# A change to a kernel

A Trainium2 kernel in raw Bass. Each change is traced through the code before it is run; then its result is given, and at the end why.

## The inputs

From the reference program:

~~~python
D_MODEL = 1024
BATCH = 1
SEQ = 512
DEPTH = 2
D_MIX = D_MODEL
MLA_HEADS = 4
MLA_NOPE = 128
MLA_ROPE = 64
MLA_V = 128
MLA_Q_RANK = 256
MLA_KV_RANK = 128
MLA_WIDTH = MLA_HEADS * MLA_V
ROPE_BASE = 10000.0
Q_BLOCK = 128
RWKV_WIDTH = D_MIX - MLA_WIDTH
RWKV_HEAD = 64
RWKV_HEADS = RWKV_WIDTH // RWKV_HEAD
DECAY_LORA = 64
AAA_LORA = 64
GATE_LORA = 128
GN_EPS = 64e-5
D_FF = 2816
CONV_W = 3
EPS = 1e-6
MLA_SIZES = (MLA_Q_RANK, MLA_KV_RANK, MLA_ROPE)
RWKV_SIZES = (RWKV_WIDTH, RWKV_WIDTH, RWKV_WIDTH, DECAY_LORA, DECAY_LORA, AAA_LORA, AAA_LORA, GATE_LORA)
MLA_IN = MLA_Q_RANK + MLA_KV_RANK + MLA_ROPE
RWKV_IN = 3 * RWKV_WIDTH + 2 * DECAY_LORA + 2 * AAA_LORA + GATE_LORA
D_IN = MLA_IN + RWKV_IN
kernel_name = 'hybrid_mla_rwkv7_convffn_adaln_encoder'
~~~

The reference program's inputs, by name, type and shape:

~~~text
x: float32 [1, 512, 1024]
c: float32 [1, 1024]
positions: int32 [1, 512]
ada_w: float32 [2, 1024, 6144]
ada_b: float32 [2, 6144]
w_in: float32 [2, 1024, 2368]
mla_q_norm: float32 [2, 256]
mla_w_uq: float32 [2, 256, 768]
mla_kv_norm: float32 [2, 128]
mla_w_ukv: float32 [2, 128, 1024]
mla_out_norm: float32 [2, 512]
rwkv_mu: float32 [2, 2, 1920]
rwkv_w0: float32 [2, 2, 512]
rwkv_w2: float32 [2, 2, 64, 512]
rwkv_a0: float32 [2, 2, 512]
rwkv_a2: float32 [2, 2, 64, 512]
rwkv_g2: float32 [2, 128, 512]
rwkv_k_k: float32 [2, 512]
rwkv_k_a: float32 [2, 512]
rwkv_r_k: float32 [2, 8, 64]
rwkv_gn_g: float32 [2, 512]
rwkv_gn_b: float32 [2, 512]
w_out: float32 [2, 1024, 1024]
ffn_w_up: float32 [2, 1024, 5632]
ffn_conv_w: float32 [2, 3, 2816]
ffn_conv_b: float32 [2, 2816]
ffn_w_down: float32 [2, 2816, 1024]
final_norm: float32 [1024]
~~~

## The kernel

This version passes the check below. Parts that the changes do not touch are left out, as marked.

~~~python
import numpy as np
import concourse.bass as bass
from concourse import mybir
from contextlib import ExitStack
F32 = mybir.dt.float32
F32R = mybir.dt.float32r
I32 = mybir.dt.int32
ALU = mybir.AluOpType
ACT = mybir.ActivationFunctionType
AX = mybir.AxisListType
P = 128
DM, SEQ, DEPTH = 1024, 512, 2
# ... lines 13 to 17 left out
RB = RW // P
C = 64
NCH = SEQ // C
NM = 4 * NCH
# ... lines 22 to 26 left out
NPROJ = 19
NTILE = NPROJ + KD
# ... lines 29 to 45 left out
class Steps:
    def __init__(self, sem, names):
        self.sem, self.names, self.turn = sem, names, 0
        self.index = {n: i for i, n in enumerate(names)}
        assert len(self.index) == len(names)
    def one(self, name):
        assert self.names[self.turn % len(self.names)] == name, (name, self.names[self.turn % len(self.names)])
        self.turn += 1
        return 1
    def at(self, name, rnd):
        return (rnd + 1) * len(self.names) + (self.index[name] + 1)
    def before(self, name, rnd):
        return rnd * len(self.names) + (self.index[name] + 1)
def trunk(nc, x, c, pos, cst, prm, tiles, mlp, ada, mlaw, lora, out):
    ctx = ExitStack()
    with ctx:
# ... lines 62 to 67 left out
        def steps(name, names):
            return Steps(ctx.enter_context(nc.semaphore(name)), names)
# ... lines 70 to 94 left out
        WORK, WORK_R = two_names("work", 24224)
# ... lines 96 to 104 left out
        at = lambda t, b: t[:, bass.ds(b * SEQ, SEQ)]
# ... lines 106 to 142 left out
        RAW = view(WORK, 4096, 4, SEQ)
# ... lines 144 to 162 left out
        XT = [view(WORK, 10240 + 1024 * p, 2, NCH, C) for p in range(2)]
        XD = view(WORK, 12288, NM, 32)
# ... lines 165 to 167 left out
        LT = WORK[:, 17440:17568]
        XC = WORK[:, 17568:17696]
        XR = WORK[:, 17696:17952]
# ... lines 171 to 207 left out
        spl_a = steps("spl_a", [f"t{k}" for k in range(3)])
        spl_q = steps("spl_q", [f"t{k}" for k in range(3)])
# ... lines 210 to 212 left out
        msp_q = steps("msp_q", ["l0"])
# ... lines 214 to 217 left out
        in_a = steps("in_a", ["raw0", "raw1", "raw2", "raw3", "xw", "xa", "txw", "xg", "txg"])
        in_v = steps("in_v", ["xw1", "xw2", "xa1", "xa2", "xg1", "xg2", "sxg"])
        rkv_a = steps("rkv_a", ["r", "k", "v"])
        rkv_v = steps("rkv_v", ["r1", "r2", "k1", "k2", "v1", "v2"])
        sta_p = steps("sta_p", [f"s{i}" for i in range(7)] + ["perm"])
        sta_a = steps("sta_a", [f"sq{i}" for i in range(7)] + [f"{w}{i}" for w in ("ln", "rs") for i in range(6)])
        sta_v = steps("sta_v", [f"kk{b}" for b in range(4)] + ["kp1", "kp2", "kp3", "kpm0", "kpm1", "qn0", "qn1", "kvn"]
                      + [f"kkn{b}" for b in range(4)])
        att_a = ["qA", "qB", "qp"]
        att_v = ["kA", "kB", "v0", "v1", "rp1", "rp2", "rp3"]
        att_p = ["qA", "qB", "qp", "kA", "kB", "v0", "v1", "perm"]
        for i in range(10):
            if i < 8:
                att_p.append(f"sc{i}")
                att_v += [f"mx{i}", f"nm{i}"]
                att_a.append(f"ex{i}")
            if 1 <= i < 9:
                att_v += [f"rc{i - 1}", f"pn{i - 1}"]
            if i >= 2:
                att_p.append(f"tr{i - 2}")
                att_a.append(f"pt{i - 2}")
            if i in (6, 9):
                att_p.append(f"pv{i // 9}")
            if i in (7, 9):
                att_v.append(f"o{i // 9}")
        att_a, att_v, att_p = steps("att_a", att_a), steps("att_v", att_v), steps("att_p", att_p)
        on_a = steps("on_a", [f"sq{i}" for i in range(4)] + ["ln", "rs"])
        on_p = steps("on_p", [f"s{i}" for i in range(4)])
        on_v = steps("on_v", [f"y{i}" for i in range(4)])
        D2, H2 = range(2), range(2)
        ear_p = steps("ear_p", ["W0", "W1", "A0", "A1"])
        ear_a = steps("ear_a", ["W0", "W1", "l0", "l1", "A0", "A1"])
        pre_a = steps("pre_a", ["Pp0", "Pi0", "Pp1", "Pi1", "f0", "f1"])
        vr_a = steps("vr_a", ["vr"])
        pre_v = steps("pre_v", ["cw0", "cw1"] + [f"{n}{d}" for d in D2 for n in ("z", "zf", "r", "em", "bb", "b")]
                      + [f"{n}{d}" for d in D2 for n in ("kd", "k")])
# ... lines 254 to 263 stand in the diff
        sc_a = steps("sc_a", ["T0", "R0", "SA0", "T1"] + [n for s in range(1, NCH) for n in [f"R{s}"] + ([f"T{s + 1}"] if s < NCH - 1 else []) + [f"SA{s}"]])
        sc_v = steps("sc_v", ["G0", "G1"] + [n for s in range(NCH - 1) for n in [f"S{s}"] + ([f"G{s + 2}"] if s < NCH - 2 else [])])
        tl_p, tl_a = steps("tl_p", ["cen", "GV", "gate"]), steps("tl_a", ["y", "sq", "cp", "ln", "rs"])
        tl_v = steps("tl_v", ["g1", "g2", "gt"])
        lane_v = sem("lane_v")
        up_p = steps("up_p", ["g0", "v0", "g1", "v1"])
        up_a = steps("up_a", ["cv0", "th0", "cv1", "th1"])
        up_v = steps("up_v", [f"{n}{q}" for q in range(2) for n in ("c1", "c2", "s", "a")])
        dnw_p = steps("dnw_p", ["w"])
        down_p = steps("down_p", [f"m{m}" for m in range(KD)])
        passed = {"sp": sem("sp_passed"), "pe": sem("pe_passed"), "dve": sem("dve_passed"), "pool": sem("pool_passed")}
        def settle(eng, name):
            eng.sem_inc(passed[name], 1)
        def credit(eng, mine):
            for s in mine:
                eng.sem_inc(s.sem, len(s.names))
        block = ctx.enter_context(nc.Block())
        @block.sync
        def _(sp):
            sp.dma_start(CACT, c.partition_broadcast(P)).then_inc(c_in, 16)
            for j in range(4):
                sp.dma_start(ADA0[j], ada[j]).then_inc(ada0_in[0], 16)
            sp.dma_start(CST[:, :], cst).then_inc(const_in, 16)
            sp.dma_start(X[:, :].rearrange("p (k t) -> p k t", k=KD), x).then_inc(x_in, 16)
            for j in range(4, 16):
                sp.dma_start(ADA0[j], ada[j]).then_inc(ada0_in[j // 4], 16)
            sp.dma_start(PR[:, :], prm[0]).then_inc(prm_in, 16)
            for s in range(3):
                sp.dma_start(ring[s], tiles[s]).then_inc(ring_in[s], 16)
            sp.dma_start(POS_IN.bitcast(I32), pos.partition_broadcast(P)).then_inc(pos_in, 16)
            def load_tile(l, t):
                sp.wait_ge(tile_done.sem, l * NTILE + t + (3 + 1))
                sp.dma_start(ring[t % 3], tiles[l * NTILE + t + 3]).then_inc(ring_in[t % 3], 16)
            def load_ada(n):
# ... lines 298 to 307 left out
            for l in range(DEPTH):
                if l:
                    sp.wait_ge(up_v.sem, up_v.before("a1", l * (NF // 2)))
# ... lines 311 to 323 left out
                for b in range(RB):
                    for i in range(3):
                        sp.wait_ge(tile_done.sem, l * NTILE + b * 3 + (7 + i + 4))
                        sp.dma_start(ring[(7 + i) % 3], tiles[l * NTILE + b * 3 + (7 + i + 3)]).then_inc(
# ... lines 328 to 332 left out
                for hp in range(HEADS // 2):
                    sp.wait_ge(att_p.sem, att_p.before("v1", l * 2 + hp))
# ... lines 335 to 343 left out
                sp.wait_ge(up_v.sem, up_v.before("a1", l * (NF // 2)))
                sp.dma_start(l_rw, lora[l]).then_inc(lora_in, 16)
                sp.wait_ge(tl_v.sem, tl_v.at("gt", l * RB + RB - 1))
                for t in range(NPROJ, NPROJ + 2):
# ... lines 348 to 350 left out
                for t in range(NPROJ + 2, NTILE - 3):
# ... lines 352 to 354 left out
                for t in range(NTILE - 3, NTILE):
# ... lines 356 to 389 left out
            for s in range(3):
                sp.wait_ge(ring_in[s], 16 * (DEPTH * NTILE // 3 + 1))
# ... lines 392 to 398 left out
        def _(pe):
            credit(pe, [tile_done, nrm_p, sta_p, att_p, on_p, ear_p, bon_p, tri_p, lev_p, sc_p, tl_p, up_p, dnw_p, down_p])
# ... lines 401 to 406 left out
            def own(s, ins, name):
                ins.then_inc(s.sem, s.one(name))
# ... lines 409 to 437 left out
            def rwkv_level(it, b, scan, early):
# ... lines 439 to 442 left out
                for d in D2:
                    for m in range(16 * d, 16 * d + 16):
                        last = pe.transpose(PS[1 + d][0:32, (m % 16) * 32:(m % 16) * 32 + 32], XD[0:32, m, :], ident[0:32, 0:32])
# ... lines 446 to 448 left out
                pe.wait_ge(lev_a.sem, lev_a.at("X1", it))
# ... lines 450 to 458 left out
                pe.wait_ge(lev_a.sem, lev_a.at("T1", it))
                for d in D2:
                    for c in range(NCH):
                        for e in range(2):
                            m = mi(d, e, c)
                            ins = mm(PS[1 + e][64 * e:64 * e + 32, (d * NCH + c) * 32:(d * NCH + c) * 32 + 32], X0T[32:64, m, :],
                                     XD[32:64, m, :], start=True, stop=True)
# ... lines 466 to 471 left out
            def scan_gram(it, s):
# ... lines 473 to 475 left out
                else:
                    pe.wait_ge(sc_v.sem, sc_v.before(f"G{NCH - 1}", it))
# ... lines 478 to 483 left out
            def scan_tokens(it, b, s):
                p = it % 2
                if s:
                    pe.wait_ge(sc_a.sem, sc_a.at(f"T{s - 1}", it))
                else:
                    pe.wait_ge(sc_a.sem, sc_a.before(f"T{NCH - 1}", it))
                    pe.wait_ge(vr_a.sem, vr_a.at("vr", it))
                for d in D2:
                    pe.transpose(PS[7][:, d * P:(d + 1) * P], BK[p][d][:, s, :, :].rearrange("p a t -> p (a t)"), ident)
                o = (V0 + b) * SEQ + C * (s - 1)
                pe.transpose(PS[7][:, 2 * P:3 * P], MIX[:, o:o + P], ident)
                own(sc_p, pe.transpose(PS[7][:, 3 * P:4 * P], VBR[p][:, C * s:C * s + P], ident), f"K{s}")
            def scan_values(it, s):
                pe.wait_ge(sc_v.sem, sc_v.at(f"G{s}", it))
                pe.wait_ge(sc_a.sem, sc_a.at(f"T{s}", it))
                for d, e in pairs:
                    last = mm(corner(PS[0], d, e), GR[s % 3][:, e, d, 0:C], TV[s % 2][:, 1, d, e * C:(e + 1) * C],
                              start=(d == 0), stop=(s == 0), skip_group_check=True)
                own(sc_p, last, f"L{s}")
            def natural(s, d):
                c = s if d == 0 else NCH - 1 - s
                return slice(c * C, (c + 1) * C)
            def scan_state(it, s):
                cur = SM[s % 2]
                pe.wait_ge(sc_v.sem, sc_v.at(f"S{s - 1}", it))
                for d, e in pairs:
                    rows = slice(64 * e, 64 * e + 64)
                    last = mm(corner(PS[0], d, e), ZR[it % 2][d][rows, s, 0, :], cur[rows, d, :], start=False, stop=True, skip_group_check=True)
                own(sc_p, last, f"R{s}")
                for d, e in pairs:
                    rows = slice(64 * e, 64 * e + 64)
                    mm(PS[2][rows, natural(s, d)], cur[rows, d, :], ZR[it % 2][d][rows, s, 1, :], start=False, stop=False, skip_group_check=True)
                if s < NCH - 1:
                    mm(PS[1][:, 2 * P:3 * P], ident, cur.rearrange("p d v -> p (d v)"), start=True, stop=False, skip_group_check=True)
# ... lines 518 to 524 stand in the diff
                    last = mm(corner(PS[1], d, e), XT[it % 2][rows, d, s, :], RHS[rows, d, :], start=(s in (0, NCH - 1) and d == 0), stop=True,
                              skip_group_check=True)
                own(sc_p, last, f"SA{s}")
            def scan_update(it, s):
                pe.wait_ge(sc_a.sem, sc_a.at(f"SA{s}", it))
                t = TV[s % 2]
                if s < NCH - 1:
                    for d, e in pairs:
                        last = mm(corner(PS[1][:, 2 * P:3 * P], d, e), t[:, 0, d, e * C:(e + 1) * C], t[:, 1, d, e * C:(e + 1) * C],
                                  start=False, stop=True, skip_group_check=True)
                    own(sc_p, last, f"S{s}")
                if s == 0:
                    pe.wait_ge(tl_a.sem, tl_a.before("y", it))
                for d, e in pairs:
                    last = mm(PS[2][64 * e:64 * e + 64, natural(s, d)], t[:, 1, d, e * C:(e + 1) * C], GR[s % 3][:, e, d, C:2 * C],
                              start=(s == 0 and d == 0), stop=(s == NCH - 1), skip_group_check=True)
                return last
            def tail_centre(it):
                pe.wait_ge(tl_a.sem, tl_a.at("y", it))
                pe.wait_ge(tl_v.sem, tl_v.before("gt", it))
                own(tl_p, mm(PS[5][:, :], centre, YS, start=True, stop=True), "cen")
            def tail_variance(it):
                pe.wait_ge(tl_a.sem, tl_a.at("sq", it))
                own(tl_p, mm(PS[6][:, :], head_ones, YQ, start=True, stop=True), "GV")
            def tail_gate(it, b):
                pe.wait_ge(tl_a.sem, tl_a.at("ln", it))
                own(tl_p, mm(PS[6][:, :], l_rw[:, b, 2, :], mix(XG), start=True, stop=True), "gate")
            def rwkv_round(l, cur, nxt):
                it, new, old = l * RB + cur, l * RB + nxt, l * RB + cur - 1
                scan, build, trail, early = cur >= 0, nxt < RB, cur > 0, nxt + 1 < RB
                for s in range(NCH):
                    if scan:
                        if s:
                            scan_state(it, s)
# ... lines 559 to 593 left out
                if build:
# ... lines 595 to 597 left out
                    pe.wait_ge(inv_v.sem, inv_v.at("x161", new))
# ... lines 599 to 611 left out
            def project(l, t, bank, part):
                pe.wait_ge(spl_q.sem, l * NTILE + t + (1 + 3))
# ... lines 614 to 616 left out
            def out_start(l, m, first, last):
                if first == 0:
                    pe.wait_ge(spl_q.sem, l * NTILE + NPROJ + m + (1 + 3))
                pe.wait_ge(y_v.sem, y_v.at(f"y{last - 1}", l))
                products(NPROJ + m, OUT_BANK[m], yhk, ylk, first, last)
            for l in range(DEPTH):
                norm_sums(2 * l)
                pe.wait_ge(spl_q.sem, l * NTILE + 2 + 3)
# ... lines 625 to 632 left out
                for b in range(RB):
                    for i in range(3):
                        t, bank = 7 + i, 4 + i
                        pe.wait_ge(spl_q.sem, l * NTILE + b * 3 + (t + 1 + 3))
                        pe.wait_ge(in_v.sem, in_v.at(("xw2", "xa2", "xg2")[i], l))
                        pe.wait_ge(rkv_v.sem, rkv_v.before(("r2", "k2", "v2")[i], l * RB + b))
# ... lines 639 to 648 left out
                for hp in range(HEADS // 2):
# ... lines 650 to 655 left out
                    pe.wait_ge(att_v.sem, att_v.before("o1", it))
                    pe.wait_ge(att_a.sem, att_a.before("pt7", it))
# ... lines 658 to 722 left out
                for m in range(2, KD):
                    pe.wait_ge(spl_q.sem, l * NTILE + NPROJ + m + (1 + 3))
                    if m >= 4:
                        pe.wait_ge(x_ready.sem, x_ready.at(f"x{m - 4}", 2 * l + 1))
                    products(NPROJ + m, OUT_BANK[m % 4], yhk, ylk, 0, KD)
# ... lines 728 to 730 left out
                def up_tile(i, q):
                    pe.wait_ge(up_v.sem, up_v.before(f"a{q}", l * (NF // 2) + i))
                    for half, part in enumerate((msp_q, msp_v)):
# ... lines 734 to 738 left out
                pe.wait_ge(up_v.sem, up_v.before("a0", l * (NF // 2)))
                pe.wait_ge(msp_q.sem, msp_q.at("l0", l * NMLP))
# ... lines 741 to 751 left out
                def down_tile(w, q, first, final):
                    for j, part in enumerate((msp_q, msp_v)):
# ... lines 754 to 773 left out
        def _(act):
            credit(act, [pro_a, nrm_a, in_a, rkv_a, sta_a, att_a, on_a, ear_a, pre_a, vr_a, tri_a, inv_a, lev_a, sc_a, tl_a, up_a, spl_a, y_a, msp_a, act_a])
# ... lines 776 to 786 left out
            def split_tile(l, t):
                act.wait_ge(ring_in[t % 3], (l * (NTILE // 3) + (t // 3 + 1)) * 16)
                F(ring_h[t % 3], ring[t % 3], ACT.Identity).then_inc(spl_a.sem, spl_a.one(f"t{t % 3}"))
            def split_half(q, half):
                F(MW_H[q][:, half], MW_IN[q][:, half], ACT.Identity).then_inc(msp_a.sem, msp_a.one(f"h{half}"))
# ... lines 792 to 800 left out
            def norm(n, h=True, first=0, last_but_one=lambda: None, second_half=lambda: None, before_rows=lambda: None):
# ... lines 802 to 815 left out
                for k in range(KD):
                    act.wait_ge(nrm_v.sem, nrm_v.at(f"t{k}", n))
                    F(hhk(k), hk(k), ACT.Identity, bias=MOD[:, h + k:h + k + 1]).then_inc(nrm_a.sem, nrm_a.one(f"h{k}"))
            def own(s, ins, name):
                ins.then_inc(s.sem, s.one(name))
            def early_decay(it, b):
                act.wait_ge(bon_p.sem, bon_p.before("BON", it))
# ... lines 823 to 825 left out
            def early_shift(it):
                for d in D2:
                    act.wait_ge(ear_a.sem, ear_a.at(f"W{d}", it))
                    own(ear_a, F(LW[d], LW[d], ACT.Identity, bias=ones[:, 0:1]), f"l{d}")
            def early_rate(it, b):
                for d in D2:
                    act.wait_ge(ear_p.sem, ear_p.at(f"A{d}", it))
                    own(ear_a, F(AA[d], facing(PS[5 + d][:, :], d), ACT.Tanh, bias=col(DR, b + DRV["a0h"] + 4 * d), scale=0.5), f"A{d}")
            def grown(it, d):
                act.wait_ge(pre_v.sem, pre_v.at(f"cw{d}", it))
                own(pre_a, F(PP[d], CW[d], ACT.Exp, scale=DECAY / 2), f"Pp{d}")
            def shrunk(it, d):
                act.wait_ge(pre_v.sem, pre_v.at(f"cw{d}", it))
                own(pre_a, F(PI[d], CW[d], ACT.Exp, scale=-DECAY / 2), f"Pi{d}")
            def factor(it, b, d):
                act.wait_ge(ear_a.sem, ear_a.at("A1", it))
                own(pre_a, F(LW[d], AA[d], ACT.Identity, bias=col(DR, b + DRV["ka_c"]), scale=col(DR, b + DRV["ka_h"])), f"f{d}")
            def backward_values(it, b):
                act.wait_ge(sc_p.sem, sc_p.before(f"K{NCH - 1}", max(it - 1, 0)))
                own(vr_a, F(VBR[it % 2][:, C:C + SEQ], mix(V0 + b)[:, ::-1], ACT.Identity), "vr")
            def triangle(it, d):
                act.wait_ge(tri_p.sem, tri_p.at(f"B{d}", it))
                for e in range(2):
                    m = mi(d, e, 0)
                    own(tri_a, F(LB[0:64, m:m + NCH, :], PS[5 + e][0:64, :].rearrange("p (c t) -> p c t", c=NCH), ACT.Identity),
                        f"B{d}{e}")
            sixteen_of = lambda parts, o: XL[parts, o:o + 512].rearrange("p (c r) -> p c r", r=32)[:, :, 0:16]
            lower, upper = slice(0, 64), slice(64, 128)
            def inverse_rows(it):
                act.wait_ge(inv_v.sem, inv_v.at("in", it))
                own(inv_a, F(LL[upper, 512:1024].rearrange("p (a j) -> p a j", j=32)[:, :, 0:16],
                             LL[lower, 512:1024].rearrange("p (a j) -> p a j", j=32)[:, :, 0:16], ACT.Identity), "low")
            def inverse_second(it):
                act.wait_ge(inv_v.sem, inv_v.at("x8", it))
# ... lines 860 to 875 stand in the diff
                scan_state(it, 0)
                if early:
                    triangle(it + 1, 0)
                for e in range(2):
                    act.wait_ge(lev_p.sem, lev_p.at(f"Z{e}", it))
                    rows = slice(64 * e, 64 * e + 32)
                    own(lev_a, F(XT[it % 2][rows, :, :, 32:64], PS[1 + e][rows, :].rearrange("p (d c t) -> p d c t", d=2, c=NCH), ACT.Identity), f"Z{e}")
            def scan_ring(it, s):
                act.wait_ge(sc_p.sem, sc_p.at(f"K{s}", it))
                own(sc_a, F(TV[s % 2].rearrange("p u d x -> p (u d x)"), PS[7][:, :], ACT.Identity), f"T{s}")
            def scan_state(it, s):
                act.wait_ge(sc_p.sem, sc_p.at(f"R{s}" if s else "L0", it))
                own(sc_a, F(RHS.rearrange("p d v -> p (d v)"), PS[0][:, 0:P], ACT.Identity), f"R{s}")
            def scan_solve(it, s):
                act.wait_ge(sc_p.sem, sc_p.at(f"SA{s}", it))
                for e in range(2):
                    rows = slice(64 * e, 64 * e + 64)
                    last = F(TV[s % 2][0:64, 1, :, e * C:(e + 1) * C], PS[1][rows, 0:P].rearrange("p (d v) -> p d v", d=2), ACT.Identity)
                own(sc_a, last, f"SA{s}")
            def tail_take(it):
                act.wait_ge(sc_p.sem, sc_p.at("Y", it))
                act.wait_ge(tl_p.sem, tl_p.before("cen", it))
                own(tl_a, F(YS, PS[2][:, :], ACT.Identity), "y")
            def tail_square(it):
                logs_next()
                act.wait_ge(tl_p.sem, tl_p.at("cen", it))
                own(tl_a, F(YQ, PS[5][:, :], ACT.Square), "sq")
                own(tl_a, F(mix(R0 + it % RB), PS[5][:, :], ACT.Identity), "cp")
            def y_head(l, k):
                F(yhk(k), yk(k), ACT.Identity).then_inc(y_a.sem, y_a.one(f"y{k}"))
            def tail_log(it):
                act.wait_ge(tl_p.sem, tl_p.at("GV", it))
                own(tl_a, F(YQ, PS[6][:, :], ACT.Ln, bias=k_gneps, scale=1.0 / 64), "ln")
# ... lines 909 to 961 left out
            def scaled(bank, dst, j):
                return F(dst, PS[bank][:, :], ACT.Identity, scale=col(DR, DRV["mu_c"] + j))
            for l in range(DEPTH):
# ... lines 965 to 973 left out
                for j in range(4):
                    split_tile(l, j + 2)
                    act.wait_ge(tile_done.sem, l * NTILE + (j + 1 + 3))
                    F(RAW[:, j, :], PS[j][:, :], ACT.Identity).then_inc(in_a.sem, in_a.one(f"raw{j}"))
                if l == 0:
                    trig()
                for j, name in enumerate(("xw", "xa", "xg")):
                    split_tile(l, j + 6)
                    act.wait_ge(tile_done.sem, l * NTILE + (4 + j + 1 + 3))
# ... lines 983 to 989 left out
                for b in range(RB):
                    for i, name in enumerate("rkv"):
                        s = (9 + i) % 3
                        act.wait_ge(ring_in[s], (l * (NTILE // 3) + b + ((9 + i) // 3 + 1)) * 16)
                        F(ring_h[s], ring[s], ACT.Identity).then_inc(spl_a.sem, spl_a.one(f"t{s}"))
                        act.wait_ge(tile_done.sem, l * NTILE + b * 3 + (7 + i + 1 + 3))
                        scaled(4 + i, MIX[:, bass.ds(b * SEQ + 4 * i * SEQ, SEQ)], b * 3 + (3 + i)).then_inc(rkv_a.sem, rkv_a.one(name))
                logs_next()
                for i in range(7):
                    if i >= 2:
                        act.wait_ge(sta_p.sem, sta_p.at(f"s{i - 2}", l))
                    if i < 3:
                        if i == 0:
                            act.wait_ge(in_a.sem, in_a.at("txg", l))
                        src = RAW[:, i, :]
                    else:
                        act.wait_ge(sta_v.sem, sta_v.at(f"kk{i - 3}", l))
                        src = mix(KK0 + i - 3)
                    F(sq[i % 2], src, ACT.Square).then_inc(sta_a.sem, sta_a.one(f"sq{i}"))
# ... lines 1009 to 1015 left out
                for hp in range(HEADS // 2):
                    it = l * 2 + hp
                    act.wait_ge(sta_v.sem, sta_v.at("kkn3", l))
                    act.wait_ge(att_p.sem, att_p.before("pv1", it))
                    for j, (name, dst) in enumerate((("qA", QN[:, 0, :]), ("qB", QN[:, 1, :]), ("qp", QPR))):
                        act.wait_ge(att_p.sem, att_p.at(name, it))
                        F(dst, PS[j][:, :], ACT.Identity, scale=SCALE).then_inc(att_a.sem, att_a.one(name))
                    for i in range(10):
# ... lines 1024 to 1029 left out
                        if i >= 2:
# ... lines 1031 to 1033 left out
                            F(PTb[e][:, :, qb * P:(qb + 1) * P], PS[2 + j % 2][:, :].rearrange("p (a b) -> p a b", a=4),
                              ACT.Identity).then_inc(att_a.sem, att_a.one(f"pt{j}"))
# ... lines 1036 to 1066 left out
                for t in range(NPROJ + 2, NTILE):
                    if t >= NPROJ + 4:
                        square(2 * l + 1, t - NPROJ - 4)
                    split_tile(l, t)
                def first_half():
                    act.wait_ge(tile_done.sem, (l + 1) * NTILE + 3)
# ... lines 1073 to 1075 left out
                with act.Fori(0, NF // 2) as i:
                    it = l * (NF // 2) + i
                    for q in range(2):
# ... lines 1079 to 1083 left out
                        act.wait_ge(up_v.sem, up_v.before(f"s{q}", it))
                        F(CV[q], PS[2 * q][:, :], ACT.Identity, bias=col(PR, i * 2 + (PRM["conv_b"] + q)),
                          scale=col(PR, i * 2 + (PRM["conv_w"] + NF + q))).then_inc(up_a.sem, up_a.one(f"cv{q}"))
                        act.wait_ge(up_v.sem, up_v.at(f"c2{q}", it))
                        act.wait_ge(up_v.sem, up_v.before(f"a{q}", it))
                        F(TH[q], CV[q], ACT.Tanh, scale=0.5).then_inc(up_a.sem, up_a.one(f"th{q}"))
                def split_acts(w, q):
                    for j in range(2):
                        F(ACT_H[q][:, j, :], MIX[:, bass.ds(w * (2 * SEQ) + j * SEQ, SEQ)], ACT.Identity).then_inc(
# ... lines 1093 to 1108 left out
        def _(dve):
            credit(dve, [x_ready, ada_done, pro_v, nrm_v, lay_v, in_v, rkv_v, sta_v, att_v, on_v, pre_v, bon_v, inv_v, sc_v, tl_v, up_v, y_v, msp_v, act_v])
# ... lines 1111 to 1168 left out
            def lanes_ready():
                dve.memset(XL[:, :], 0.0).then_inc(lane_v, 1)
                dve.wait_ge(lane_v, 1)
                dve.tensor_copy(XL[:, :].rearrange("p (a x) -> p a x", x=33)[:, :, 0], ones[:, 0:32]).then_inc(lane_v, 1)
                for p in range(2):
                    dve.memset(VBR[p][:, 0:C], 0.0).then_inc(lane_v, 1)
            def own(s, ins, name):
                ins.then_inc(s.sem, s.one(name))
# ... lines 1177 to 1237 left out
            def inverse_16_first(it):
                dve.wait_ge(inv_v.sem, inv_v.at("x7", it))
                own(inv_v, products(cube(0, 8, 8, 8), square(LL, 256, 8, 8), square(XL, 0, 8, 8), 8, 8, 8), "m8")
                dve.wait_ge(inv_v.sem, inv_v.at("m8", it))
                own(inv_v, dve.tensor_reduce(LT[:, 0:64], LTMP[:, 0:512].rearrange("p (x j) -> p x j", j=8), AX.X, ALU.add), "t8")
            def inverse_16_second(it):
                own(inv_v, dve.tensor_copy(XC[:, 0:64].rearrange("p (a j) -> p a j", a=8), square(XL, 264, 8, 8).rearrange("p j a -> p a j")), "r8")
                dve.wait_ge(inv_v.sem, inv_v.at("r8", it))
                own(inv_v, products(cube(512, 8, 8, 8), XC[:, 0:64].rearrange("p (x j) -> p x j", j=8),
                                    LT[:, 0:64].rearrange("p (x j) -> p x j", j=8), 8, 8, 8), "n8")
            def inverse_16_end(it):
                dve.wait_ge(inv_v.sem, inv_v.at("n8", it))
                own(inv_v, dve.tensor_reduce(square(XL, 8, 8, 8), cube(512, 8, 8, 8), AX.X, ALU.add), "x8")
                dve.wait_ge(inv_v.sem, inv_v.at("x8", it))
                for name, half, o in (("xa", upper, 256), ("xb", lower, 0)):
                    own(inv_v, dve.tensor_copy(XC[half].rearrange("p (c j) -> p c j", c=8), square(XL, o, 8, 16, lower)), name)
            t16, x16 = LT.rearrange("p (c a) -> p c a", c=8), XR.rearrange("p (a j) -> p a j", a=16)
            def inverse_32_first(it):
                dve.wait_ge(inv_a.sem, inv_a.at("low", it))
                dve.wait_ge(inv_v.sem, inv_v.at("xb", it))
                own(inv_v, products(cube(0, 8, 16, 16), square(LL, 512, 16, 16), XC.rearrange("p (c j) -> p c j", c=8), 16, 8, 16), "m16")
            def inverse_32_mid(it):
                dve.wait_ge(inv_v.sem, inv_v.at("m16", it))
                own(inv_v, dve.tensor_reduce(t16, cube(0, 8, 16, 16), AX.X, ALU.add), "t16")
            def inverse_32_second(it):
                dve.wait_ge(inv_a.sem, inv_a.at("rb", it))
                dve.wait_ge(inv_v.sem, inv_v.at("t16", it))
                for h in range(2):
                    nj = 8 + 8 * h
                    own(inv_v, products(cube(512 * h, 8, 8, nj), x16[:, 8 * h:8 * h + 8, 0:nj], t16[:, :, 0:nj], 8, 8, nj), f"n16{h}")
            def inverse_32_end(it):
                for h in range(2):
                    dve.wait_ge(inv_v.sem, inv_v.at(f"n16{h}", it))
                    own(inv_v, dve.tensor_reduce(square(XL, 16 + 8 * h, 8, 8), cube(512 * h, 8, 8, 8 + 8 * h), AX.X, ALU.add), f"x16{h}")
                dve.wait_ge(inv_v.sem, inv_v.at("x161", it))
# ... lines 1273 to 1286 stand in the diff
                    f"G{s}")
            def scan_state(it, s):
                dve.wait_ge(sc_p.sem, sc_p.at(f"S{s}", it))
                own(sc_v, TTT(SM[(s + 1) % 2], PS[1][:, 2 * P:3 * P].rearrange("p (d v) -> p d v", d=2),
                              EM[it % 2][:, :, s].unsqueeze(2).to_broadcast([P, 2, C]), ALU.mult), f"S{s}")
            def tail_norm(it, b):
                dve.wait_ge(tl_p.sem, tl_p.at("gate", it))
                dve.wait_ge(tl_a.sem, tl_a.at("rs", it))
                own(tl_v, STT(YQ, mix(R0 + b), col(PR, b + PRM["gn_g"]), YQ, ALU.mult, ALU.mult), "g1")
                dve.wait_ge(tl_v.sem, tl_v.at("g1", it))
                own(tl_v, STT(YQ, YQ, col(PR, b + PRM["gn_b"]), yk(4 + b), ALU.add, ALU.add), "g2")
                dve.wait_ge(tl_v.sem, tl_v.at("g2", it))
                own(tl_v, TTT(yk(4 + b), YQ, PS[6][:, :], ALU.mult), "gt")
            def y_rest(l, k):
                dve.wait_ge(y_a.sem, y_a.at(f"y{k}", l))
                TTT(ylk(k), yk(k), plain(yhk(k)), ALU.subtract).then_inc(y_v.sem, y_v.one(f"y{k}"))
            def rwkv_round(l, cur, nxt):
                it, new, old = l * RB + cur, l * RB + nxt, l * RB + cur - 1
                scan, build, trail, early = cur >= 0, nxt < RB, cur > 0, nxt + 1 < RB
                for s in range(NCH):
                    if scan and s < NCH - 1:
                        scan_state(it, s)
                    if scan and s < NCH - 2:
                        scan_ring(it, s + 2)
                    if build:
                        if s == 0:
                            if scan:
                                keys(new, nxt, 0)
                            inverse_in(new)
                            inverse_half(new)
                            if scan:
                                keys(new, nxt, 1)
                        if s == 1:
                            if scan:
                                bonus(new, nxt)
                            inverse_8(new, 1, 5)
                        if s == 2:
                            inverse_8(new, 5, 8)
                            inverse_16_first(new)
                        if s == 3:
                            inverse_16_second(new)
                            inverse_16_end(new)
                        if s == 4:
                            bonus_end(new, nxt)
                            inverse_32_first(new)
                        if s == 5:
                            inverse_32_mid(new)
                        if s == 6:
                            inverse_32_second(new)
                        if s == 7:
                            if trail:
                                tail_norm(old, cur - 1)
                            if early:
                                for d in D2:
                                    decay_sum(new + 1, d)
                            inverse_32_end(new)
                            inverse_out(new)
                    if trail and not build:
                        if s in (1, 3):
                            y_rest(l, s - 1)
                            y_rest(l, s)
                        if s == 6:
                            y_rest(l, 4)
                            y_rest(l, 5)
                            tail_norm(old, cur - 1)
                            y_rest(l, KD - 2)
                if build:
                    scan_ring(new, 0)
                    if early:
                        if scan:
# ... lines 1357 to 1364 stand in the diff
                    scan_ring(new, 1)
            def norm_rows(n, sc, sh):
                def rest(k):
                    dve.wait_ge(nrm_a.sem, nrm_a.at(f"h{k}", n))
                    STT(hlk(k), hk(k), MOD[:, sh + k:sh + k + 1], plain(hhk(k)), ALU.add, ALU.subtract).then_inc(
                        nrm_v.sem, nrm_v.one(f"l{k}"))
                dve.wait_ge(nrm_a.sem, nrm_a.at("rstd", n))
                for k in range(KD):
                    STT(hk(k), xk(k), MOD[:, sc + k:sc + k + 1], rs[1], ALU.mult, ALU.mult).then_inc(nrm_v.sem, nrm_v.one(f"t{k}"))
                    if k:
                        rest(k - 1)
                rest(KD - 1)
            def rest_mlp(l, u, q):
                dve.wait_ge(msp_a.sem, msp_a.at("h1", l * NMLP + u))
                TTT(MW_L[q][:, 1], MW_IN[q][:, 1], plain(MW_H[q][:, 1]), ALU.subtract).then_inc(msp_v.sem, msp_v.one("l1"))
            def shift(bank, dst, j, s, a, b, rnd):
                STT(dst[:, 1:SEQ], PS[bank][:, 0:SEQ - 1], col(PR, j + PRM["mu0"]), dst[:, 1:SEQ], ALU.mult, ALU.add).then_inc(s.sem, s.one(a))
                dve.wait_ge(s.sem, s.at(a, rnd))
                return STT(dst[:, 0:SEQ - 1], PS[bank][:, 1:SEQ], col(PR, j + PRM["mu1"]), dst[:, 0:SEQ - 1], ALU.mult, ALU.add)
            for l in range(DEPTH):
                dve.wait_ge(prm_in, (l + 1) * 16)
                dve.wait_ge(mod_kept, 8 if l == 0 else l * 24 + 22)
                def lay(ins, name):
                    ins.then_inc(lay_v.sem, lay_v.one(name))
                    dve.wait_ge(lay_v.sem, lay_v.at(name, l))
                pcol = lambda n, w: PR[:, PRM[n]:PRM[n] + w]
                dcol = lambda n, w: DR[:, DRV[n]:DRV[n] + w]
                lay(TTT(MOD[:, 0:16], MODR[:, 0:16], PR[:, 0:16], ALU.add), "modA")
                lay(TSC(MOD[:, 8:16], MOD[:, 8:16], 1.0, None, ALU.add), "modA1")
                lay(TSC(dcol("w0h", 16), pcol("w0", 16), 0.5, None, ALU.mult), "w0h")
                lay(TSC(dcol("ka_h", 4), pcol("k_a", 4), 0.5, None, ALU.mult), "kah")
                lay(TSC(dcol("ka_c", 4), pcol("k_a", 4), -0.5, 1.0, ALU.mult, ALU.add), "kac")
                lay(TSC(dcol("r_kh", 4), pcol("r_k", 4), 0.5, None, ALU.mult), "rkh")
                lay(TTT(dcol("mu_c", 15), pcol("mu0", 15), pcol("mu1", 15), ALU.add), "mu01")
# ... lines 1399 to 1403 left out
                for j, name in enumerate(("xw", "xa", "xg")):
# ... lines 1405 to 1408 left out
                    elif j < 2:
# ... lines 1410 to 1487 left out
                for p in range(2):
                    for e in range(2):
                        dve.memset(XT[p][64 * e + 32:64 * e + 64, :, :, 0:32], 0.0).then_inc(lane_v, 1)
# ... lines 1491 to 1507 left out
                for m in range(KD):
                    dve.wait_ge(tile_done.sem, l * NTILE + (NPROJ + m + 1 + 3))
# ... lines 1510 to 1530 left out
                                ALU.mult).then_inc(up_v.sem, up_v.one(f"a{q}"))
                if l + 1 < DEPTH:
                    up_tiles(0, 2, 40)
                    dve.wait_ge(mod_kept, 24)
                else:
                    dve.wait_ge(mod_kept, 48)
                lay(TTT(MOD[:, 40:48], MODR[:, 40:48], PR[:, 40:48], ALU.add), "modC")
                if l + 1 < DEPTH:
                    up_tiles(2, NF // 2 - 2, 0)
                else:
                    up_tiles(0, NF // 2, None)
                def rest_acts(w, q):
                    for j in range(2):
                        block, rest = (t[:, bass.ds(w * (2 * SEQ) + j * SEQ, SEQ)] for t in (MIX, MIX_R))
                        dve.wait_ge(act_a.sem, act_a.at(f"h{j}", l * NDN + w))
                        TTT(rest, block, plain(ACT_H[q][:, j, :]), ALU.subtract).then_inc(act_v.sem, act_v.one(f"l{j}"))
                rest_acts(0, 0)
                rest_acts(1, 1)
                rest_mlp(l, NUP + 1, 1)
                with dve.Fori(1, NDN // 2) as i:
                    for q in range(2):
                        rest_acts(i * 2 + q, q)
                        rest_mlp(l, i * 2 + (NUP + q), q)
                        if l + 1 < DEPTH and q == 0:
                            ada_cols(i * 2 + 34, i + 41)
                rest_acts(NDN - 1, 0)
                rest_mlp(l, NMLP - 1, 0)
                for m in range(KD):
                    dve.wait_ge(down_p.sem, down_p.at(f"m{m}", l))
                    STT(xk(m), PS[DN_BANK[m]][:, :], MOD[:, 40 + m:41 + m], xk(m), ALU.mult, ALU.add).then_inc(
                        x_ready.sem, x_ready.one(f"x{m}"))
            dve.wait_ge(nrm_a.sem, nrm_a.at("rstd", 2 * DEPTH))
            for k in range(KD):
                STT(xk(k), xk(k), CST[:, K_GAIN + k:K_GAIN + k + 1], rs[1], ALU.mult, ALU.mult).then_inc(
# ... lines 1565 to 1571 stand in the diff
                pool.tensor_tensor(ring_l[s], ring[s], plain(ring_h[s]), ALU.subtract).then_inc(spl_q.sem, spl_q.one(f"t{s}"))
            def rest_mlp(n, q):
# ... lines 1574 to 1585 stand in the diff
                with pool.Fori(0, NMLP // 2) as i:
                    for q in range(2):
                        rest_mlp(l * NMLP + i * 2 + (1 + q), 1 - q)
def _blocks(w, starts, width=P):
    rows = w.shape[0]
    return np.stack([w[:, s:s + width].reshape(rows // P, P, width).transpose(1, 0, 2) for s in starts])
def _columns(v):
    return np.ascontiguousarray(v.reshape(-1, P).T)
def _constants():
    cst = np.zeros((P, NCST), np.float32)
    i = np.arange(P)
    cst[:, K_ID:K_ID + P] = np.eye(P)
    cst[:, K_ONE:K_ONE + P] = 1
    cst[:, K_BD:K_BD + P] = i[:, None] // 64 == i[None, :] // 64
    cst[i, K_SWAP + (i ^ 32)] = 1
    cst[:, K_CEN:K_CEN + P] = np.eye(P) - (i[:, None] // C == i[None] // C) / C
    for d in range(2):
        t = i[None] % C if d == 0 else C - 1 - i[None] % C
        cst[:, K_GM + P * d:K_GM + P * d + P] = np.where(i[None] < C, (i[:, None] >= C) & (i[:, None] % C < i[None]), i[:, None] % C <= t)
    cst[:, K_SCAN:K_SCAN + SEQ] = np.arange(SEQ) % C != 0
    half = ROPE // 2
    cst[:, K_FREQ] = (np.float32(10000.0) ** (-np.arange(half, dtype=np.float32) / np.float32(half)))[i % half]
    for e in range(2):
        cst[:, K_HEAD + e] = i // 64 == e
    cst[:, K_SIGN] = np.where(i % 64 < 32, -1, 1)
    cst[:, K_EPS], cst[:, K_GNEPS], cst[:, K_KKEPS] = EPS, GN_EPS, KK_EPS
    return cst
def kernel(**inputs):
    import concourse.bacc as bacc
    from concourse.bass_utils import run_bass_kernel_spmd
    a = {k: np.asarray(v) for k, v in inputs.items()}
    cst = _constants()
    cst[:, K_GAIN:K_GAIN + KD] = _columns(a["final_norm"])
    arrays = {"x_dram": np.ascontiguousarray(a["x"][0].T.reshape(KD, P, SEQ).transpose(1, 0, 2)),
# ... lines 1620 to 1668 left out
~~~

## The check

Each version is built for the chip and then run in the instruction-level simulator with its race detector on. The run must end, and the outputs must be finite and agree with the reference within bounds. A version can fail by a data race, a semaphore race, a deadlock, NaN or inf, wrong values, a read of memory that it has not written, or a refusal by the build. The simulator fills memory that was never written with NaN and refuses most reads of bytes that still belong to an earlier tile. The race detector takes semaphore waits and drains, with what follows from them, as order. Queue order serves between TensorE's matmuls and transposes, except in the row-tile case below; on another engine it does not order a compute instruction's write after an earlier compute instruction's read, whatever the distance. It also counts as data races, when nothing orders them, two engines on one PSUM bank and 32-partition quadrant, reads included; two matmuls from different row tiles of one tiling mode into one bank and quadrant; and two Pool instructions in which different Q7 cores both read or both write the same 16 partitions, the cores being counted from each operand's start partition. A wait on an engine's compute instruction covers its earlier compute instructions. Most reads of SBUF or PSUM bytes last written under another tensor's name are refused, padding included.

## Change 1, to the kernel above

~~~diff
--- before.py
+++ after.py
@@ -254,10 +254,11 @@
         bon_v, bon_p = steps("bon_v", ["kbs", "kbr", "bon"]), steps("bon_p", ["BON"])
         tri_p, tri_a = steps("tri_p", ["B0", "B1"]), steps("tri_a", [f"B{d}{e}" for d in D2 for e in D2])
         inv_v = steps("inv_v", ["in", "half", "x1"] + [f"{n}{i}" for i in range(2, 8) for n in "mx"]
-                      + ["m8", "t8", "r8", "n8", "x8", "xa", "xb", "m16", "t16", "n160", "n161", "x160", "x161", "join", "out", "d0", "d1"])
+                      + ["m8", "t8", "r8", "n8", "x8", "xa", "xb", "m16", "t16", "n160", "n161", "x160", "x161", "join", "out"])
         inv_a = steps("inv_a", ["low", "x22", "ra", "rb"])
         lev_p = steps("lev_p", ["X0", "X1", "T0", "T1", "Z0", "Z1"])
-        lev_a = steps("lev_a", ["X0", "X1", "D0", "D1", "T0", "T1", "Z0", "Z1"])
+        lev_a = steps("lev_a", ["X0", "X1", "T0", "T1", "Z0", "Z1"])
+        dia_q = steps("dia_q", [f"d{e}{q}" for q in range(2) for e in range(2)])
         sc_p = steps("sc_p", ["G0", "K0", "G1", "L0", "K1"] + [n for s in range(NCH) for n in ([f"R{s}"] if s else []) + [f"SA{s}"]
                      + ([f"G{s + 2}"] if s < NCH - 2 else []) + (["S0", "L1"] if s == 0 else [f"L{s + 1}", f"S{s}"] if s < NCH - 1 else [])
                      + ([f"K{s + 2}"] if s < NCH - 2 else [])] + ["Y"])
@@ -518,7 +519,7 @@
             def scan_solve(it, s):
                 pe.wait_ge(sc_a.sem, sc_a.at(f"R{s}", it))
                 if s == 0:
-                    pe.wait_ge(inv_v.sem, inv_v.at("d1", it))
+                    pe.wait_ge(dia_q.sem, dia_q.at("d11", it))
                     pe.wait_ge(lev_a.sem, lev_a.at("Z1", it))
                 for d, e in pairs:
                     rows = slice(64 * e, 64 * e + 64)
@@ -860,16 +861,11 @@
                 own(inv_a, F(sixteen_of(lower, 528), sixteen_of(upper, 0), ACT.Identity), "x22")
                 for name, half in (("ra", upper), ("rb", lower)):
                     own(inv_a, F(XR[half].rearrange("p (a j) -> p j a", a=16), sixteen_of(upper, 0), ACT.Identity), name)
-            def diagonal(it, q):
-                src = XD[32 * q:32 * q + 32].rearrange("p (d e c) t -> p e d c t", d=2, e=2)[:, 1]
-                own(lev_a, F(XT[it % 2][64 + 32 * q:96 + 32 * q, :, :, 32 * q:32 * q + 32], src, ACT.Identity), f"D{q}")
             def level(it, early):
                 sixteen = lambda ap: ap.rearrange("p (a b) -> p a b", a=16)
                 for d in D2:
                     act.wait_ge(lev_p.sem, lev_p.at(f"X{d}", it))
                     own(lev_a, F(X0T[0:32, 16 * d:16 * d + 16, :], sixteen(PS[1 + d][0:32, :]), ACT.Identity), f"X{d}")
-                for q in range(2):
-                    diagonal(it, q)
                 for d in D2:
                     act.wait_ge(lev_p.sem, lev_p.at(f"T{d}", it))
                     own(lev_a, F(X0T[32:64, 16 * d:16 * d + 16, :], sixteen(PS[1 + d][64 * d + 32:64 * d + 64, :]), ACT.Identity), f"T{d}")
@@ -1273,14 +1269,11 @@
                 own(inv_v, dve.tensor_copy(square(XL, 272, 8, 16, lower), square(XL, 16, 8, 16, upper)), "join")
             def inverse_out(it):
                 dve.wait_ge(lev_p.sem, lev_p.before("Z1", it))
-                dve.wait_ge(lev_a.sem, lev_a.before("D1", it))
+                dve.wait_ge(dia_q.sem, dia_q.before("d11", it))
+                dve.wait_ge(lev_a.sem, lev_a.before("Z1", it))
                 dve.wait_ge(inv_v.sem, inv_v.at("join", it))
                 settle(dve, "dve")
                 own(inv_v, dve.transpose(XD[0:64].rearrange("p m t -> p t m"), XL[0:64, 0:1024].rearrange("p (c i) -> p i c", c=32)), "out")
-            def diagonal(it, q):
-                dve.wait_ge(inv_v.sem, inv_v.at("out", it))
-                src = XD[32 * q:32 * q + 32].rearrange("p (d e c) t -> p e d c t", d=2, e=2)[:, 0]
-                own(inv_v, dve.tensor_copy(XT[it % 2][32 * q:32 * q + 32, :, :, 32 * q:32 * q + 32], src), f"d{q}")
             def scan_ring(it, s):
                 dve.wait_ge(sc_p.sem, sc_p.at(f"G{s}", it))
                 own(sc_v, TTT(GR[s % 3].rearrange("p e d x -> p e (d x)"), PAIR[:, :, 0:256], gmask.unsqueeze(1).to_broadcast([P, 2, 256]), ALU.mult),
@@ -1357,8 +1350,6 @@
                             dve.wait_ge(sc_p.sem, sc_p.at("Y", it))
                         queries(new + 1, nxt + 1, 0)
                         removals(new + 1, nxt + 1, 0)
-                    for q in range(2):
-                        diagonal(new, q)
                     if early:
                         queries(new + 1, nxt + 1, 1)
                         removals(new + 1, nxt + 1, 1)
@@ -1565,7 +1556,7 @@
                     x_ready.sem, x_ready.one(f"x{k}"))
         @block.gpsimd
         def _(pool):
-            credit(pool, [spl_q, msp_q])
+            credit(pool, [spl_q, msp_q, dia_q])
             def rest_tile(t, n):
                 s = t % 3
                 pool.wait_ge(spl_a.sem, n + (1 + 3))
@@ -1574,12 +1565,22 @@
                 pool.wait_ge(msp_a.sem, msp_a.at("h0", n))
                 pool.tensor_tensor(MW_L[q][:, 0], MW_IN[q][:, 0], plain(MW_H[q][:, 0]), ALU.subtract).then_inc(
                     msp_q.sem, msp_q.one("l0"))
+            def diagonals(it):
+                pool.wait_ge(inv_v.sem, inv_v.at("out", it))
+                pool.wait_ge(lane_v, 2 * (it // RB + 1) * 2 + 2)
+                for q in range(2):
+                    parts = XD[32 * q:32 * q + 32].rearrange("p (d e c) t -> p e d c t", d=2, e=2)
+                    for e in range(2):
+                        pool.tensor_copy(XT[it % 2][64 * e + 32 * q:64 * e + 32 * q + 32, :, :, 32 * q:32 * q + 32], parts[:, e]).then_inc(
+                            dia_q.sem, dia_q.one(f"d{e}{q}"))
             for l in range(DEPTH):
                 with pool.Fori(0, (NPROJ + 2) // 3) as i:
                     for t in range(3):
                         rest_tile(t, l * NTILE + i * 3 + t)
                 pool.wait_ge(att_p.sem, att_p.at("pv1", l * 2 + 1))
                 settle(pool, "pool")
+                for it in range(l * RB, l * RB + RB):
+                    diagonals(it)
                 for t in range(NPROJ + 2, NTILE):
                     rest_tile(t, l * NTILE + t)
                 rest_mlp(l * NMLP, 0)
~~~

### Trace

1. The diff, hunk by hunk.
- Hunk 1: `inv_v` loses "d0" and "d1", `lev_a` loses "D0" and "D1", and a new list `dia_q` = d00, d10, d01, d11 appears (q outer, e inner).
- Hunk 2: PE `scan_solve` at s == 0 waits on `dia_q` "d11" in place of `inv_v` "d1".
- Hunk 3: the ACT `diagonal` (XD to XT partitions 64..127) and its two calls in `level` go.
- Hunk 4: DVE `inverse_out` waits on `dia_q.before("d11")` and `lev_a.before("Z1")` in place of `lev_a.before("D1")`; the DVE `diagonal` goes.
- Hunk 5: the two DVE `diagonal` calls go.
- Hunk 6: `dia_q` joins Pool's credit.
- Hunk 7: Pool gets `diagonals(it)`: waits on `inv_v` "out" and `lane_v`, four `tensor_copy` from XD to `XT[it % 2]`, called for RB values of `it` per layer.

2. Semaphore arithmetic. Pool calls `one` in the order q=0: "d00", "d10"; q=1: "d01", "d11", which matches the list. The credit is 4, and round `it` ends at 4 + 4(it+1). `at("d11", it)` = (it+1)·4 + 4 is 8 for it=0 and 36 for it=7, the end of that round. `before("d11", it)` = 4·it + 4 is 4 for it=0, met by the credit, and 8 for it=1, the end of round 0. Both agree with the increments.

3. The `lane_v` target is 2·(it//RB + 1)·2 + 2: 6 for layer 0 and 10 for layer 1. The printed increments are four in `lanes_ready` (XL memset, XL copy, two VBR memsets) and four per layer from `dve.memset(XT[p][64 * e + 32:64 * e + 64, :, :, 0:32], 0.0)`. With one `lanes_ready` call ahead of them, the total is 8 after layer 0's memsets and 12 after layer 1's, so 6 and 10 stand two short of the full count. The call site of `lanes_ready` is left out. Does the shortfall matter? Pool first waits on `inv_v.at("out", it)`, a DVE instruction of `rwkv_round`, and a wait on an engine's compute instruction covers its earlier compute instructions. The memsets stand at the printed lines 1488 to 1490, and the calls of `rwkv_round` are not printed. All increments come from DVE alone, so one particular memset brings the count to 6. No deadlock follows, since 6 ≤ 8 and 10 ≤ 12. The memsets write partitions 32..63 and 96..127 at columns 0:32, whereas Pool writes those partitions at columns 32:64, so the bytes are disjoint.

4. Operands. XD and XT are views of `WORK`, the name that `dve.transpose(XD[0:64]...)` writes under and that the removed copies used. No PSUM operand reaches Pool. NM = 32 = 2·2·8, so `parts[:, e]` is [32, 2, 8, 32], and the XT slice is [32, d=2, c=8, 32]. The shapes match, and each has three free dims, as the removed copies had. Whether the build accepts a Pool copy whose input and output start on different partitions, the Trainium skill does not say; that stays open as a possible refusal.

5. Neighbours on Pool. The four copies follow each other with increments only; no wait stands between them. The check counts cores from each operand's start partition, so a 32-partition operand gives its first 16 partitions to core 0 and the next 16 to core 1.

| copy | reads XD | writes XT |
|---|---|---|
| d00 | 0..31 | 0..31 |
| d10 | 0..31 | 64..95 |
| d01 | 32..63 | 32..63 |
| d11 | 32..63 | 96..127 |

Among these four, d00 and d10 both read 0..15 with core 0 and 16..31 with core 1: the same cores. d01 and d11 likewise agree on 32..63. The four write ranges are disjoint. The copies do not conflict with one another, and `diagonals(it+1)` repeats the same mapping.

6. The copies against the 128-partition Pool instructions around them. `rest_tile` issues `pool.tensor_tensor(ring_l[s], ring[s], plain(ring_h[s]), ...)`, taken as a full-partition operand from partition 0, where core k serves 16k..16k+15. In d01 the read of partitions 32..47 falls to core 0 and in `rest_tile` to core 2; the write of 64..79 in d10 falls to core 0 against core 4. The rule names two Pool instructions in which different cores both read or both write the same 16 partitions, so these pairs need an order. The Trainium skill, "GPSIMD Engine Reference", warns that each core starts the next Pool instruction as soon as its own share of the previous one is done, so queue order is no barrier.

7. Before the first copy. The loop has run 21 tiles, t = 0..20 of the layer, since (19+2)//3 = 7 trips of 3. Is the last `rest_tile` ordered ahead of d00? Pool waits on `att_p` "pv1" and on `inv_v` "out". PE waits `spl_q.sem` up to `l * NTILE + b * 3 + (t + 1 + 3)` = 9+9+4 = 22 before attention, which covers tile 18. Tiles 19 and 20 need values 23 and 24, and PE waits for those only in `out_start` and later, after the builds begin. Pool never waits on `spl_q` in printed lines. Whether the end of `pool.Fori` drains the engine is not shown. On the printed lines, tiles 19 and 20 are unordered against `diagonals(0)`.

8. After the last copy. `diagonals(l*RB+3)` is followed by `rest_tile(21, ...)`, which waits `spl_a.sem` ≥ n+4, ACT's `split_tile(l, 21)` in `for t in range(NPROJ + 2, NTILE)`. That loop comes after ACT's rounds, where `scan_solve` waits on `sc_p` "SA0" of it=3, and PE issued that matmul behind `dia_q.at("d11", 3)`. This side is closed through the chain.

9. Removed waits. DVE's `diagonal(new)` stood after `inverse_out(new)` and wrote `XT[new % 2]`, last read by PE in `scan_solve(new-2, 7)`. Pool now has the waits on "out" and `lane_v`. DVE's `scan_state(it, s)` in the same round waits on `sc_p` "S0".."S6" of it = new−1, later on PE than every solve of new−2, and precedes `inverse_out(new)` at s == 7. The overwrite is covered for new ≥ 1; across the layer boundary the whole MLP lies between. XD is rewritten by the next transpose only after `dia_q.before("d11", it)`, and PE's XD reads stay behind `lev_p.before("Z1")`. ACT's "Z" copies write partitions 0..31 and 64..95 at columns 32:64, Pool writes those partitions at 0:32: no shared bytes.

10. Deadlock. Pool needs "out" of `it`, which needs Pool's round it−1 only. `out_start` needs tiles 19 and 20, already issued before the copies. `settle(pool, "pool")` keeps its place ahead of the new waits. No cycle appears.

11. Weighing. Counts, names, shapes and the cross-engine hazards close. A refusal over partition-shifted Pool copies would come first but rests on no printed line. The `lane_v` count is short yet harmless on the printed lines. What remains is step 7: the shifted copies d10, d01 and d11 put cores 0 and 1 on partitions that cores 2 to 7 serve in `rest_tile` for tiles 19 and 20, with no semaphore between them, on every schedule, in layer 0. An unseen drain, or a rule limited to shared bytes, would clear it. The forecast is a data race on Pool at the first `diagonals` call.

Verdict before the run: it fails with a data race (chance of passing: 40 in 100).

### Result

The version failed with a data race.

~~~text
RaceCondition: Serialization hazard (Pool instruction with Q7 core 4 writing SBUF partitions 64-79 then Pool instruction with Q7 core 0 writing SBUF partitions 64-79): the earlier instruction is Pool instruction #32 and engine Pool is only synchronized with Pool instructions through #30 when the current instruction issues; two Q7 cores both reading, or both writing, the same 16 SBUF partitions at the same time can corrupt data and hang the Pool engine (seen on trn2 hardware). Make the Pool engine wait for the earlier instruction's completion before it issues the current one.
Earlier instruction:
I-12285 :  PL TensorTensor wait:S[spl_a]>=R[Pool_tmp_12282] out=[dt.float32r@proj_weights_parts_set+2048:[[3072, 128], [1, 1024]]] in=[dt.float32@proj_weights_set+2048:[[3072, 128], [1, 1024]], dt.float32@proj_weights_hi_parts_set+2048:[[3072, 128], [1, 1024]]] op=AluOpType.subtract  update:S[spl_q]++1
Current instruction:
I-12293 :  PL TensorCopy out=[dt.float32@work_set+1560576:[[24224, 32], [64, 16], [1, 32]]] in=[dt.float32@work_set+12544:[[24224, 32], [512, 2], [1, 256]]]  update:S[dia_q]++1
~~~

## Trying a fix

Step 7 found it: instruction #32 is tile 20's `rest_tile` (offset 2048, `spl_q`), core 4 on 64-79; the current copy is d10, core 0 there. Pool is synchronized only through #30. Pool needs its own `spl_q` completion, once per layer, before the copies.

~~~diff
--- before.py
+++ after.py
@@ -1580,4 +1580,5 @@
                 pool.wait_ge(att_p.sem, att_p.at("pv1", l * 2 + 1))
                 settle(pool, "pool")
+                pool.wait_ge(spl_q.sem, l * NTILE + (NPROJ + 2 + 3))
                 for it in range(l * RB, l * RB + RB):
                     diagonals(it)
~~~

The credit of 3 plus 21 tiles gives 24 in layer 0 and 51 in layer 1, exactly tile 20's increment, so every earlier Pool instruction is complete before d00. Those tiles are already issued, so no deadlock follows. The copies share one core mapping. The remaining risk is a hidden fault: the return to `rest_tile(21)`, closed by step 8's chain, or the `lane_v` target. Both look harmless, so a pass is likely. Chance of passing: 82 in 100.

The patched version passed the check.

The pass confirms that the single `spl_q` wait closes the reported hazard, and that neither the `lane_v` target nor the return to `rest_tile(21)` fails the check; the patched version was not run on a chip. The patch cures the fault: it supplies a real completion wait, where Pool gives up only running the first copies beside the tail of tile 20. The copies stay on Pool, and no other printed place needs mending.

## Why change 1 failed

The deciding rule is the check's, restated in the message: two Pool instructions in which different Q7 cores both write, or both read, the same 16 partitions must be ordered by the first one's completion, through a wait or an explicit drain on Pool or a chain of waits over other engines, whatever the bytes. The waits on "out" and `lane_v` gave none. The passing kernel had no such Pool copies; DVE and ACT made them.

The message says such overlap can corrupt data and hang Pool on trn2. The Trainium skill, "GPSIMD Engine Reference", confirms that consecutive Pool instructions are no barrier.

The trace in hindsight. Steps 6 and 7 decided it. The result settles step 7's doubt, since the end of `pool.Fori` gave no order that cleared the hazard, and step 4's, since the build accepted partition-shifted Pool copies. Step 6 took `rest_tile` as 128 partitions without printed shapes; the message confirms it. Step 3 rested on the left-out call of `lanes_ready` and step 8 on ACT's left-out rounds. The patched version keeps the `lane_v` wait, adds no wait among the copies or after the last one, and passes, which agrees with steps 3, 5 and 8.

To carry over. When a change puts Pool instructions on operands that start at a partition other than 0, map cores to partitions for them and for the Pool instructions before and after, and look for a wait on the earlier one's completion, on Pool itself or through a chain over other engines as in step 8, or an explicit drain on Pool, wherever different cores both read or both write the same 16 partitions, even in different tensors.
